# A change to a kernel

A Trainium2 kernel in Tile for eight cores. Each change is traced through the code before it is run; then its result is given, and at the end why.

## The inputs

From the reference program:

~~~python
D_MODEL = 1024
BATCH = 1
SEQ = 256
DEPTH = 2
GRID_W = 64
CTX_LEN = 256
EPS = 1e-6
GLA_HEADS = 4
GLA_DV = D_MODEL // 2 // GLA_HEADS
GLA_DK = GLA_DV // 2
GLA_RANK = 16
GLA_NORMALIZER = 16.0
GLA_CHUNK = 64
CONV_CH = D_MODEL // 2
CONV_WIDTH = 31
ATT_HEAD_DIM = 128
ATT_HEADS = D_MODEL // ATT_HEAD_DIM
ATT_KV_HEADS = max(1, ATT_HEADS // 4)
ATT_BLOCK = 128
ROPE_THETA = 10000.0
MOE_GROUPS = 4
MOE_EXPERTS_PER_GROUP = 4
MOE_EXPERTS = MOE_GROUPS * MOE_EXPERTS_PER_GROUP
MOE_TOP_K = 2
MOE_HIDDEN = D_MODEL // 2
N_EVEN = (DEPTH + 1) // 2
N_ODD = DEPTH // 2
EVEN_SPLITS = [GLA_HEADS * GLA_DK, GLA_HEADS * GLA_DK, GLA_HEADS * GLA_DV, GLA_HEADS * GLA_DV,
               GLA_RANK, GLA_RANK, CONV_CH, CONV_CH]
EVEN_IN = int(sum(EVEN_SPLITS))
EVEN_MIX = GLA_HEADS * GLA_DV + CONV_CH
ODD_IN = (ATT_HEADS + 2 * ATT_KV_HEADS) * ATT_HEAD_DIM
ODD_MIX = ATT_HEADS * ATT_HEAD_DIM
kernel_name = "hybrid_gla_conv_gqa_hmoe_dit"
~~~

The reference program's inputs, by name, type and shape, before any split over the cores:

~~~text
x: bfloat16 [1, 256, 1024]
c: bfloat16 [1, 1024]
ctx: bfloat16 [1, 256, 1024]
c_ctx: bfloat16 [1024]
ada_w: bfloat16 [2, 1024, 6144]
ada_b: bfloat16 [2, 6144]
even_w_in: bfloat16 [1, 1024, 2592]
even_dec_w_f: bfloat16 [1, 16, 256]
even_dec_b_f: bfloat16 [1, 256]
even_dec_w_b: bfloat16 [1, 16, 256]
even_dec_b_b: bfloat16 [1, 256]
even_gla_norm_g: bfloat16 [1, 128]
even_conv_w: bfloat16 [1, 31, 1, 512]
even_conv_b: bfloat16 [1, 512]
even_conv_norm_g: bfloat16 [1, 512]
even_conv_norm_b: bfloat16 [1, 512]
even_w_out: bfloat16 [1, 1024, 1024]
odd_w_in: bfloat16 [1, 1024, 1536]
odd_q_norm_g: bfloat16 [1, 128]
odd_k_norm_g: bfloat16 [1, 128]
odd_w_out: bfloat16 [1, 1024, 1024]
moe_w_group: bfloat16 [2, 1024, 4]
moe_b_group: bfloat16 [2, 4]
moe_w_router: bfloat16 [2, 1024, 4, 4]
moe_b_router: bfloat16 [2, 4, 4]
moe_w_gate: bfloat16 [2, 16, 1024, 512]
moe_w_up: bfloat16 [2, 16, 1024, 512]
moe_w_down: bfloat16 [2, 16, 512, 1024]
final_norm_g: bfloat16 [1024]
~~~

## The kernel

This version passes the check below. Parts that the changes do not touch are left out, as marked.

~~~python
from concourse import mybir
import concourse.bass as bass
import numpy as np
from contextlib import ExitStack
import ml_dtypes
G = [list(range(8))]
A = mybir.AluOpType
F = mybir.ActivationFunctionType
X = mybir.AxisListType.X
bf = mybir.dt.bfloat16
f32 = mybir.dt.float32
hf = mybir.dt.float16
ALL = ("core_a", "core_b", "hbm")
HD = ("core_a", "core_b")
EPS = 1e-6
def dump(nc, name, ap):
    pass
def input_shard_spec():
    return {
        "c": (None, ALL),
        "c_ctx": (ALL,),
        "ada_w": (None, ALL, None),
# ... lines 23 to 35 left out
    same = (i[:, None] // 64) == (i[None, :] // 64)
# ... lines 37 to 54 left out
def rope_table():
    t = np.arange(256)
    inv = 10000.0 ** (-np.arange(32) / 32.0)
    ang = np.concatenate([(t // 64)[:, None] * inv, (t % 64)[:, None] * inv], axis=1)
    cos2 = np.repeat(np.cos(ang), 2, axis=1)
    s = np.sin(ang)
    sin2 = np.stack([-s, s], axis=-1).reshape(256, 128)
    return np.concatenate([cos2, sin2], axis=1).astype(np.float32)
def kernel(tc, ins, outs):
    nc = tc.nc
    V, S, P, T = nc.vector, nc.scalar, nc.gpsimd, nc.tensor
# ... lines 66 to 68 left out
    with tc.sbuf_pool(name="sb", bufs=1) as sb, tc.psum_pool(name="ps", bufs=1) as psp, ExitStack() as stack:
        early = stack.enter_context(tc.sbuf_pool(name="early", bufs=1))
        cur = [early]
        def st(shape, dt=bf, name=None):
            return cur[0].tile(shape, dt, name=name)
        def pt_(shape, dt=bf, name=None):
            return sb.tile(shape, dt, name=name)
        def ps32(name="p"):
            return psp.tile([128, 512], f32, name=name, tag="bank", bufs=8)
        def psbf(name="pt", dt=bf):
            return psp.tile([128, 1024], dt, name=name, tag="bank", bufs=8)
        last = {"act": None, "table": None}
        def after(inst, dep, kind=mybir.DependencyClass.NoSync):
            tc.add_manual_dep(inst.ins, dep.ins.name, mybir.DependencyInfo(kind, mybir.DependencyReason.DATA), reason="order")
        def table(name):
            i = S.preload_act_table_set(name)
            if last["act"] is not None:
                after(i, last["act"])
            last["table"] = i
        def act(o, i, f, **kw):
            r = S.activation(o, i, f, **kw)
            if last["table"] is not None:
                after(r, last["table"])
            last["act"] = r
            return r
# ... lines 94 to 98 left out
        wd = pt_([128, 2, 4, 1024], name="wd")
        adaw = (ada0[:], wd[:].rearrange("p e f n -> p (e f n)")[:, 0:6144])
        xin = st([128, 4, 1024], name="xin")
        vr = st([96, 128], name="vr")
# ... lines 103 to 113 left out
        def wsl(dst, start, n, eng=None):
            return nc.sync.dma_start(out=dst, in_=win[:, bass.ds(start, n)].rearrange("(k p) n -> p k n", p=128))
# ... lines 116 to 121 left out
        for t in range(4):
            nc.sync.dma_start(out=xin[:, t], in_=ins["ctx" if t < 2 else "x"][0, 128 * (t % 2):128 * (t % 2) + 128, :])
        nc.scalar.dma_start(out=adaw[0][:, 0:2048], in_=ins["ada_w"][0, :, 0:2048])
        cw = st([32, 128], name="cw")
        nc.sync.dma_start(out=cst[:, 0:128], in_=cdram[:, 0:128])
# ... lines 127 to 141 left out
        def big(o, i, behind=None):
            d = nc.sync.dma_start(out=o, in_=i)
            if len(bulk) >= depth[0]:
                after(d, bulk[-depth[0]], mybir.DependencyClass.Sync)
            if behind is not None:
                after(d, behind, mybir.DependencyClass.Sync)
            bulk.append(d)
        def wcol(dst, start):
            big(dst, win[:, bass.ds(start, 64)].rearrange("(k p) n -> p k n", p=128))
        wcol(wv[:], 512 + 64 * pid)
        wcol(wk[:, :, 0:64], 256 + 64 * hd)
        wcol(wq[:, :, 0:64], 64 * hd)
        wcol(wrc[:, :, 2, :], 2080 + 64 * pid)
        wcol(wrc[:, :, 1, :], 1568 + 64 * pid)
        wcol(wrc[:, :, 0, :], 1024 + 64 * pid)
        depth[0] = 2
        big(adaw[0][:, 2048:4096], ins["ada_w"][0, :, 2048:4096])
        big(adaw[0][:, 4096:6144], ins["ada_w"][0, :, 4096:6144])
        for q in range(3):
            big(adaw[1][:, 2048 * q:2048 * q + 2048], ins["ada_w"][1, :, 2048 * q:2048 * q + 2048])
        fn8 = st([8, 128], name="fn8")
        nc.sync.dma_start(out=fn8[:], in_=ins["final_norm_g"][:].rearrange("(r f) -> r f", f=128))
        xo = st([64, 1024], name="xo")
        nc.sync.dma_start(out=xo[0:32, :], in_=ins["ctx"][0, bass.ds(pid * 32, 32), :])
        nc.sync.dma_start(out=xo[32:64, :], in_=ins["x"][0, bass.ds(pid * 32, 32), :])
        v4 = st([128, 3, 4], name="v4")
        nc.sync.dma_start(out=v4[:, 1, :], in_=ins["even_conv_norm_g"][0].rearrange("(q j) -> q j", j=4))
        nc.sync.dma_start(out=v4[:, 2, :], in_=ins["even_conv_norm_b"][0].rearrange("(q j) -> q j", j=4))
        for r in range(4):
            nc.sync.dma_start(out=v4[32 * r:32 * r + 32, 0, :], in_=ins["even_gla_norm_g"][0].rearrange("(q j) -> q j", j=4))
        wout = pt_([128, 2, 4, 1024], name="wout")
        for h in range(2):
            for j in range(2):
                big(wout[:, h, 2 * j:2 * j + 2], ins["even_w_out"][0].rearrange("(h q j) n -> q h j n", h=2, j=4)[:, h, 2 * j:2 * j + 2])
        rw = pt_([128, 2, 8, 20], name="rw")
        rb = pt_([1, 2, 20], name="rb")
        for l in range(2):
            nc.sync.dma_start(out=rw[:, l, :, 0:4], in_=ins["moe_w_group"][l].rearrange("(k p) n -> p k n", p=128))
            nc.sync.dma_start(out=rw[:, l, :, 4:20], in_=ins["moe_w_router"][l].rearrange("(k p) g e -> p k (g e)", p=128))
        nc.sync.dma_start(out=rb[0:1, :, 0:4], in_=ins["moe_b_group"][:, :].unsqueeze(0))
        nc.sync.dma_start(out=rb[0:1, :, 4:20], in_=ins["moe_b_router"][:, :, :].rearrange("l g e -> l (g e)").unsqueeze(0))
        def down_weights(l, wd, behind=None, part=slice(0, 4)):
            for h, e in [(h, e) for h in range(2) for e in range(2)][part]:
                big(wd[:, e, 2 * h:2 * h + 2], ins["moe_w_down"][l, e].rearrange("(k p) n -> p k n", p=128)[:, 2 * h:2 * h + 2], behind=behind)
        def moe_weights(l, mk, tiles, behind=None, part=slice(0, 8)):
            wg, wu = tiles
            for e, h, w_, nm in [(e, h, w_, nm) for e in range(2) for h in range(2) for w_, nm in ((wg, "gate"), (wu, "up"))][part]:
                ks = slice(4 * h, 4 * h + 4)
                big(w_[:, e, ks], ins["moe_w_" + nm][l, e].rearrange("(k p) n -> p k n", p=128)[:, ks], behind=behind)
        mw0 = tuple(pt_([128, 2, 8, 512], name=n_ + "0") for n_ in ("wg", "wu"))
        moe_weights(0, None, mw0, part=slice(0, 2))
        owin = pt_([128, 8, 1536], name="owin")
        ropet = nc.inline_tensor(rope_table(), name="ropet")
        rope = pt_([128, 256], f32, name="rope")
        V.memset(rope[64:96, 0:128], 1.0)
        V.memset(rope[64:96, 128:256], 0.0)
        for j in (0, 1, 3):
            nc.sync.dma_start(out=rope[32 * j:32 * j + 32, :], in_=ropet[bass.ds(pid * 32, 32), :])
        gqk0 = pt_([128, 128], name="gqk0")
        nc.sync.dma_start(out=gqk0[0:64, :], in_=ins["odd_q_norm_g"][:, :].broadcast_to([64, 128]))
        nc.sync.dma_start(out=gqk0[64:128, :], in_=ins["odd_k_norm_g"][:, :].broadcast_to([64, 128]))
        iot = pt_([128, 64], f32, name="iot")
        iotd = nc.inline_tensor(np.tile(np.arange(64, dtype=np.float32) - 1000.0, (128, 1)), name="iotd")
        nc.sync.dma_start(out=iot[:], in_=iotd[:, :])
        wup = pt_([128, 256], name="wup")
        V.memset(wup[:], 0.0)
        eps = pt_([128, 1], f32, name="eps")
        V.memset(eps[:], EPS)
        onef = pt_([1, 128], f32, name="onef")
        V.memset(onef[:], 1.0)
        sel2 = pt_([2, 64], f32, name="sel2")
        P.tensor_copy(sel2[:], cst[0:2, 896:960])
        identh = pt_([128, 128], hf, name="identh")
        V.tensor_copy(identh[:], ident)
        def tt(o, a, b, op, eng=None):
            return (eng or V).tensor_tensor(o, a, b, op)
        def rstd_from(dst, src, scale):
            act(dst, src, F.Ln, scale=scale, bias=eps[0:dst.shape[0], :])
            act(dst, dst, F.Exp, scale=-0.5)
        def log_sigmoid(o, i, tmp, behind=None):
            r = act(tmp, i, F.Abs)
            if behind is not None:
                after(r, behind)
            act(tmp, tmp, F.Exp, scale=-1.0)
            act(tmp, tmp, F.Ln, bias=1.0)
            return V.scalar_tensor_tensor(o, i, 0.0, tmp, A.min, A.subtract)
        def sigmoid(o, i, behind=None):
            log_sigmoid(o, i, o, behind)
            act(o, o, F.Exp)
        def collective(dst, srcs, kind, pat, dsts=None, **kw):
            with tc.collective(replica_groups=G, shared_outs=[dst], sems=1) as cc:
                (r,) = cc.sems
                inc = 0
                for d, s_ in zip(dsts or [dst], srcs):
                    inc += cc.remote_dma_broadcast_einops(d, s_, remote_sem=r, **{kind: pat}, **kw)
                cc.wait_inc(r, inc, acquire=[dst])
        def warm(n, behind=None):
            p = ps32()
            for i in range(n):
                m = T.matmul(p[:, 0:256], lhsT=wup[:, 0:128], rhs=wup[:], start=True, stop=True)
                if behind is not None and i == 0:
                    after(m, behind)
            return m
        th = st([128, 2], f32, name="th")
        act(th[:], c_sb[:], F.Exp, scale=-1.0)
        sc_ = st([128, 2], hf, name="silc")
        V.tensor_scalar(th[:], th[:], 1.0, None, A.add)
        V.reciprocal(th[:], th[:])
        tt(sc_[:], th[:], c_sb[:], A.mult)
        vrT = pt_([128, 96], f32, name="vrT")
        adab = vrT[:]
        def adabias():
            pv = psbf()
            T.transpose(pv[:, 0:96], vr[:], ident[0:96, 0:96])
            bias_copy.append(V.tensor_copy(vrT[:], pv[:, 0:96]))
        sent, bias_copy, m0r = [], [], []
        def mod_part(pieces, name):
# ... lines 259 to 261 left out
            for l, a, b in pieces:
                for q in range(a, b):
                    T.matmul(pm[:, 2 * j:2 * j + 2], lhsT=adaw[l][:, 128 * q:128 * q + 128], rhs=sc_[:], start=True, stop=True)
                    j += 1
            ms = st([128, 2 * n], f32, name=name + "s")
            sent.append(V.tensor_copy(ms[:], pm[:, 0:2 * n]))
            mg = st([128, 8, 2 * n], f32, name=name + "g")
            collective(mg[:], [ms[:]], "repeat", "R p f -> S p R f")
            adabias()
            mr = pt_([128, n, 2], f32, name=name)
            m0r.append(V.tensor_reduce(mr[:].rearrange("p n c -> p (n c)"), mg[:].rearrange("p r f -> p f r"), X, A.add))
            j = 0
            for l, a, b in pieces:
                tt(mr[:, j:j + b - a, :], mr[:, j:j + b - a, :], adab[:, 48 * l + a:48 * l + b].unsqueeze(2).broadcast_to([128, b - a, 2]), A.add)
                j += b - a
            return mr
        m0 = mod_part([(0, 0, 16)], "m0")
        m0l = V.tensor_scalar(m0[:, 8:16, :], m0[:, 8:16, :], 1.0, None, A.add)
        ss = st([128, 4], f32, name="ss")
        h0 = st([128, 8, 512], hf, name="h0")
# ... lines 282 to 300 left out
        wzT = st([32, 8, 128], name="wzT")
        S.copy(wzT[:].rearrange("p k f -> p (k f)"), pz[0:32, :])
        pv2 = psbf()
        taps = T.transpose(pv2[:, 0:32], cw[:], ident[0:32, 0:32])
# ... lines 305 to 311 left out
        def diags(n, eng):
            for _ in range(n):
                if eng is P:
                    diagd[1] -= 1
                t = diagd[1] if eng is P else diagd[0]
                if eng is V:
                    diagd[0] += 1
                d_ = eng.tensor_scalar(diag[:, t, :], ident, cwT[:, t:t + 1], None, A.mult)
                if eng is V:
                    after(d_, m0l)
# ... lines 322 to 326 left out
        def wdec(w2):
            pw = ps32()
            for k in range(4):
                m_ = T.matmul(pw[:, 128 * k:128 * k + 128], lhsT=wzT[:, 4 * w2 + k, :], rhs=dwb[:], start=True, stop=True)
                if w2 == 0 and k == 0:
                    after(m_, h0l[0])
            after((S.copy, V.tensor_copy)[w2](wvz[:, 4 * w2:4 * w2 + 4, 64:192], pw[:].rearrange("p (k f) -> p k f", k=4)), m0l)
        h0l = [None]
        def h0t(ks, h):
            b_ = psbf(dt=hf)
            for j, k in enumerate(ks):
                for t in range(2):
                    h0l[0] = T.transpose(b_[:, 256 * j + 128 * t:256 * j + 128 * t + 128], xn[:, 2 * h + t, 128 * k:128 * k + 128], identh[:])
            for j, k in enumerate(ks):
                c = slice(256 * j, 256 * j + 256)
                if h == 0:
                    act(h0[:, k, 0:256], b_[:, c], F.Identity, scale=m0[:, 8 + k, 0:1], bias=m0[:, k, 0:1])
                else:
                    V.tensor_scalar(h0[:, k, 256:512], b_[:, c], m0[:, 8 + k, 1:2], m0[:, k, 1:2], A.mult, A.add)
        KG = (range(0, 2), range(2, 5), range(5, 8))
        h0t(KG[0], 0)
# ... lines 348 to 360 left out
        for k, t in [(k, t) for k in range(8) for t in range(4)]:
            T.matmul(pvz[t // 2][:, t % 2, :], lhsT=h0[:, k, 128 * t:128 * t + 128], rhs=wvz[:, k, :], start=(k == 0 and t % 2 == 0), stop=False, skip_group_check=True)
            if k == 7:
                T.matmul(pvz[t // 2][:, t % 2, 64:192], lhsT=ones[0:1, :], rhs=decb[:], start=False, stop=True, skip_group_check=True)
        for h in range(2):
            V.tensor_copy(vt[:, 2 * h:2 * h + 2, :], pvz[h][:, :, 0:64])
        def chan(w):
            pp = ps32()
            for k in range(8):
                mi = T.matmul(pp[0:64, 0:256], lhsT=wrc[:, k, w, :], rhs=h0[:, k, 0:256], start=(k == 0), stop=(k == 7))
                if w == 2 and k == 0:
                    after(mi, taps)
                T.matmul(pp[64:128, 0:256], lhsT=wrc[:, k, w, :], rhs=h0[:, k, 256:512], start=(k == 0), stop=(k == 7))
            return pp
# ... lines 375 to 380 left out
        for h in range(2):
            a_ = az[:, 256 * h:256 * h + 256]
            a3 = a_.rearrange("p (t f) -> p t f", t=2)
            act(a3, pvz[h][:, :, 64:192], F.Abs)
            act(a_, a_, F.Exp, scale=-1.0)
            azl = act(a_, a_, F.Ln, bias=1.0)
            V.scalar_tensor_tensor(la[:, 2 * h:2 * h + 2, :], pvz[h][:, :, 64:192], 0.0, a3, A.min, A.subtract)
        pA = ps32()
        for t in range(4):
            T.matmul(pA[0:64, 128 * t:128 * t + 128], lhsT=la[:, t, 0:64], rhs=mskf, start=True, stop=True)
            T.matmul(pA[64:128, 128 * t:128 * t + 128], lhsT=la[:, t, 64:128], rhs=mskb, start=True, stop=True)
        pL = ps32()
        for t in range(4):
# ... lines 394 to 404 left out
        def qproj(ks):
            for k in ks:
                T.matmul(pq[:], lhsT=wq[:, k, :], rhs=h0[:, k, :], start=(k == 0), stop=(k == 7))
# ... lines 408 to 422 left out
        for t in range(4):
            for h in range(2):
                rr = slice(64 * h, 64 * h + 64)
                T.matmul(pU[h][:, 64 * t:64 * t + 64], lhsT=ktt[rr, t, :], rhs=vt[rr, t, :], start=True, stop=True)
        Us = zsb[:].rearrange("p t (h f) -> p (t h) f", h=2)
        for h in range(2):
# ... lines 429 to 431 left out
            for t in range(4):
                c = 2 * t + h
                s_ = 3 - c if c < 4 else 11 - c
                S.copy(Us[64:128, s_, :], pu[64:128, t, :])
        Ts = az[:].rearrange("p (s f) -> p s f", s=8)
        Ss = st([128, 8, 64], name="Ss")
# ... lines 438 to 441 left out
        for s_ in range(7):
            S.copy(Ss[0:64, s_ + 1, :], Ts[0:64, s_, :])
            ssl = P.tensor_copy(Ss[64:128, bo[s_ + 1], :], Ts[64:128, s_, :])
            if s_ < 6:
                V.scalar_tensor_tensor(Ts[:, s_ + 1, :], Ts[:, s_, :], eL[:, s_:s_ + 1], Us[:, s_ + 1, :], A.mult, A.add)
        patf, patb = ps32(), ps32()
        for t in range(4):
            c = slice(128 * t, 128 * t + 128)
            T.matmul(patf[:, c], lhsT=kt[0:64, c], rhs=qt[0:64, c], start=True, stop=True)
            T.matmul(patb[:, c], lhsT=kt[64:128, c], rhs=qt[64:128, c], start=True, stop=True)
        atf = st([128, 4, 128], hf, name="atf")
        atb = st([128, 4, 128], hf, name="atb")
        P.memset(atf[:], 0.0)
        P.memset(atb[:], 0.0)
        imsk = st([128, 2, 128], mybir.dt.uint16, name="imsk")
        after(V.tensor_copy(imsk[:].rearrange("p a b -> p (a b)"), cst[:, 128:384]), m0l)
        V.copy_predicated(atf[:], imsk[:, 0:1, :].broadcast_to([128, 4, 128]), patf[:].rearrange("p (t f) -> p t f", t=4))
        V.copy_predicated(atb[:], imsk[:, 1:2, :].broadcast_to([128, 4, 128]), patb[:].rearrange("p (t f) -> p t f", t=4))
        sg = st([128, 256], f32, name="sg")
        u = st([128, 286], hf, name="u")
        P.memset(u[:, 0:15], 0.0)
        P.memset(u[:, 271:286], 0.0)
        sigmoid(sg[:], pcg[:, 0:256], azl)
        tt(u[:, 15:271], pca[:, 0:256], sg[:], A.mult)
        tt(qs[:], qt[:].rearrange("p (c t) -> p c t", c=8), eL[:, 8:16].unsqueeze(2).broadcast_to(C8), A.mult)
        pr_ = chan(0)
        pc = ps32()
        def taps_of(ts):
            for t in ts:
                r_ = T.matmul(pc[:, 0:256], lhsT=diag[:, t, :], rhs=u[:, t:t + 256], start=(t == 0), stop=(t == 30))
            return r_
        cl = taps_of(range(14))
        po = ps32()
        PO = [(r, i, slice(64 * r, 64 * r + 64), slice(128 * i, 128 * i + 128), 2 * r + i) for r in range(2) for i in range(2)]
        for r, i, rr, c, t in PO:
            m_ = T.matmul(po[rr, c], lhsT=vt[:, t, :], rhs=atf[:, t, :], start=(i == 0), stop=False, skip_group_check=True)
            if t == 0:
                after(m_, cl)
            T.matmul(po[rr, c], lhsT=vt[:, t, :], rhs=atb[:, t, :], start=False, stop=False, skip_group_check=True)
        rsil = st([128, 256], f32, name="rsil")
        rg = st([128, 8, 32], hf, name="rg")
        sigmoid(rsil[:], pr_[:, 0:256])
        tt(rg[:].rearrange("p s t -> p (s t)"), pr_[:, 0:256], rsil[:], A.mult)
        taps_of(range(14, 31))
        cv = st([128, 8, 32], hf, name="cv")
        act(cv[:].rearrange("p s t -> p (s t)"), pc[:, 0:256], F.Identity, bias=convb)
        rgo, cvo, oo = (pt_([128, 4, 64], hf, name=n_) for n_ in ("rgo", "cvo", "oo"))
        def to_owner(cc, q_, d_, src):
            return sum(cc.remote_dma_broadcast_einops(d_[:, :, 32 * h:32 * h + 32], src[64 * h:64 * h + 64], remote_sem=cc.sems[q_],
                       rearrange="R (p j) S f -> S (R p) j f", sizes={"j": 4}, strict_dest=False) for h in range(2))
        for r, i, rr, c, t in PO:
            for h in range(2):
                ch = 2 * t + h
                T.matmul(po[rr, 128 * i + 64 * h:128 * i + 64 * h + 64], lhsT=Ss[:, ch, :], rhs=qs[:, ch, :], start=False, stop=(h == 1), skip_group_check=True)
        osb = st([128, 8, 32], hf, name="osb")
        V.tensor_copy(osb[:].rearrange("p s t -> p (s t)"), po[:, 0:256])
        dump(nc, "osb", osb[:])
        pmm = ps32()
        for j_ in range(80):
            l_, q_ = (j_ + 16) // 48, (j_ + 16) % 48
            T.matmul(pmm[:, 2 * j_:2 * j_ + 2], lhsT=adaw[l_][:, 128 * q_:128 * q_ + 128], rhs=sc_[:], start=True, stop=True)
        msm = st([128, 160], f32, name="msm")
        S.copy(msm[:], pmm[:, 0:160])
        mg = st([128, 8, 160], f32, name="mg")
        with tc.collective(replica_groups=G, shared_outs=[rgo[:], cvo[:], oo[:], mg[:]], sems=4) as cc:
            i1, i0, i2 = to_owner(cc, 1, rgo, rg), to_owner(cc, 0, cvo, cv), to_owner(cc, 2, oo, osb)
            i3 = cc.remote_dma_broadcast_einops(mg[:], msm[:], remote_sem=cc.sems[3], repeat="R p f -> S p R f")
            cc.wait_inc(cc.sems[0], i0, acquire=[cvo[:]])
            cc.wait_inc(cc.sems[1], i1, acquire=[rgo[:]])
            cc.wait_inc(cc.sems[2], i2, acquire=[oo[:]])
            cc.wait_inc(cc.sems[3], i3, acquire=[mg[:]])
        xT = pt_([128, 8, 64], f32, name="xT")
        pt = psbf()
        for k in range(8):
            T.transpose(pt[:, 64 * k:64 * k + 64], xo[:, 128 * k:128 * k + 128], ident[0:64, 0:64])
        xtc = S.copy(xT[:].rearrange("p k t -> p (k t)"), pt[:, 0:512])
        N4 = [128, 4, 64]
        v4f = pt_([128, 3, 4], f32, name="v4f")
        after(S.copy(v4f[:], v4[:]), xtc)
        glag, cng, cnb = v4f[:, 0, :], v4f[:, 1, :], v4f[:, 2, :]
        csq = st(N4, name="csq")
        tt(csq[:], cvo[:], cvo[:], A.mult)
        pcs = ps32()
        for j in range(4):
            T.matmul(pcs[:, 0:64], lhsT=ones, rhs=cvo[:, j, :], start=(j == 0), stop=(j == 3))
        for j in range(4):
            csl = T.matmul(pcs[:, 64:128], lhsT=ones, rhs=csq[:, j, :], start=(j == 0), stop=(j == 3))
        rgg = st(N4, hf, name="rgg")
        tt(rgg[:], rgo[:], glag.unsqueeze(2).broadcast_to(N4), A.mult)
        dump(nc, "oo", oo[:])
        def bc32(a):
            return a.unsqueeze(3).broadcast_to([128, a.shape[1], a.shape[2], 32])
        def v4d(a):
            return a.rearrange("p k (c t) -> p k c t", t=32)
        def shift_rows(sh, l, name, behind=None):
            n = 32 * sh.shape[2]
            rwf = pt_([128, 8, 20], f32, name=name + "rw")
            after(P.tensor_copy(rwf[:], rw[:, l]), ssl)
            rbf = pt_([1, 20], f32, name=name + "rb")
            after(P.tensor_copy(rbf[:], rb[:, l, :]), ssl)
            pl = ps32()
            C = n // 32
            for k in range(8):
                m_ = T.matmul(pl[0:C, 0:20], lhsT=sh[:, k, :], rhs=rwf[:, k, :], start=(k == 0), stop=False)
                if k == 0 and behind is not None:
                    after(m_, behind)
            T.matmul(pl[0:C, 0:20], lhsT=onef[:, 0:C], rhs=rbf[:], start=False, stop=True)
            l2 = pt_([C, 20], f32, name=name + "l2")
            S.copy(l2[:], pl[0:C, 0:20])
            T.matmul(pl[0:n, 32:52], lhsT=sel2[0:C, 0:n], rhs=l2[:], start=True, stop=True)
            base = pt_([n, 20], f32, name=name + "base")
            V.tensor_copy(base[:], pl[0:n, 32:52])
            sh16 = st([128, 8, n], bf, name=name + "sh")
            P.tensor_copy(v4d(sh16[:]), bc32(sh))
            psh = psbf()
            for k in range(8):
                m_ = T.transpose(psh[0:n, 128 * k:128 * k + 128], sh16[:, k, :], ident)
                if k == 0 and behind is not None:
                    after(m_, behind)
            shr = pt_([n, 1024], bf, name=name + "sr")
            S.copy(shr[:, 0:512], psh[0:n, 0:512])
            V.tensor_copy(shr[:, 512:1024], psh[0:n, 512:1024])
            return shr, rwf, base
        mix = pt_([128, 2, 4, 64], hf, name="mix")
        mu = st([128, 64], hf, name="mu")
        V.tensor_scalar(mu[:], pcs[:, 0:64], 1.0 / 512, None, A.mult)
        mu2 = st([128, 64], f32, name="mu2")
        tt(mu2[:], mu[:], mu[:], A.mult)
        var = st([128, 64], f32, name="var")
        vari = V.scalar_tensor_tensor(var[:], pcs[:, 64:128], 1.0 / 512, mu2[:], A.mult, A.subtract)
        mm = pt_([128, 80, 2], f32, name="mm")
        landed_mods = [None]
        def mods(a_, b_, plus, behind):
            r = V.tensor_reduce(mm[:, a_:b_].rearrange("p n c -> p (n c)"), mg[:, :, 2 * a_:2 * b_].rearrange("p r f -> p f r"), X, A.add)
            if behind is not None:
                after(r, behind)
            landed_mods[0] = r
            l_ = tt(mm[:, a_:b_], mm[:, a_:b_], adab[:, 16 + a_:16 + b_].unsqueeze(2).broadcast_to([128, b_ - a_, 2]), A.add)
            for q in plus:
                l_ = V.tensor_scalar(mm[:, 8 * q:8 * q + 8, :], mm[:, 8 * q:8 * q + 8, :], 1.0, None, A.add)
            return l_
        lrs = st([128, 64], hf, name="lrs")
        act(var[:], var[:], F.Ln, bias=eps[:])
        act(lrs[:], var[:], F.Exp, scale=-0.5)
        t2 = st(N4, hf, name="t2")
        t2c = st(N4, hf, name="t2c")
        tt(t2[:], cvo[:], mu[:].unsqueeze(1).broadcast_to(N4), A.subtract)
        after(tt(t2[:], t2[:], lrs[:].unsqueeze(1).broadcast_to(N4), A.mult), mods(0, 24, (2,), vari))
        moe_weights(0, None, mw0, landed_mods[0], slice(2, 8))
        for j in range(4):
            V.tensor_scalar(t2[:, j, :], t2[:, j, :], cng[:, j:j + 1], cnb[:, j:j + 1], A.mult, A.add)
        V.tensor_scalar(t2c[:], t2[:], -40.0, None, A.max)
        t3 = st(N4, f32, name="t3")
        t4 = st(N4, hf, name="t4")
        act(t3[:], t2c[:], F.Exp, scale=-1.0)
        act(t3[:], t3[:], F.Ln, bias=1.0)
        act(t4[:], t3[:], F.Exp, scale=-1.0)
        tt(mix[:, 1], t2[:], t4[:], A.mult)
        osq = st(N4, name="osq")
        tt(osq[:], oo[:], oo[:], A.mult)
        pss = ps32()
        for j in range(4):
            T.matmul(pss[:, 0:64], lhsT=b32, rhs=osq[:, j, :], start=(j == 0), stop=(j == 3))
        ors = st([128, 64], hf, name="ors")
        orl = st([128, 64], f32, name="orl")
        act(orl[:], pss[:, 0:64], F.Ln, scale=1.0 / 128, bias=eps[:])
        act(ors[:], orl[:], F.Exp, scale=-0.5)
        t1 = st(N4, hf, name="t1")
        tt(t1[:], oo[:], rgg[:], A.mult)
        tt(mix[:, 0], t1[:], ors[:].unsqueeze(1).broadcast_to(N4), A.mult)
        g1, sh2, sc2, g2, sh1b, sc1b, g1b, sh2b, sc2b, g2b = (mm[:, 8 * i:8 * i + 8, :] for i in range(10))
        sr0 = shift_rows(sh2, 0, "s0")
        pouts = []
        for q in range(2):
            pouts.append((4 * q, 4 * q + 4, ps32()))
        for m_ in (0, 1):
            for k0, _, pout in pouts:
                for d in range(4):
                    for i in range(4):
                        T.matmul(pout[:, 64 * d:64 * d + 64], lhsT=wout[:, m_, i, 128 * (k0 + d):128 * (k0 + d) + 128], rhs=mix[:, m_, i, :],
                                 start=(m_ == 0 and d == 0 and i == 0), stop=(m_ == 1 and i == 3), skip_group_check=True)
        def owin_load(k, behind):
            big(owin[:, k:k + 2], ins["odd_w_in"][0].rearrange("(k p) n -> p k n", p=128)[:, k:k + 2], behind=behind)
        pouts = [(a_, b_, p_[:, 0:256]) for a_, b_, p_ in pouts]
        x1l = [None]
        def add_mod(xold, parts, g, sc, name, bf_=True):
            n = xold.shape[2]
            xn_ = pt_([128, 8, n], f32, name=name + "x")
            am = pt_([128, 8, n], f32, name=name + "a")
            if bf_:
                amb = pt_([128, 8, n], bf, name=name + "ab")
            sq = pt_([128, 8, n], bf, name=name + "q")
            for k0, k1, y in parts:
                ks = slice(k0, k1)
                tt(v4d(xn_[:, ks]), y.rearrange("p (k c t) -> p k c t", k=k1 - k0, t=32), bc32(g[:, ks]), A.mult)
                tt(xn_[:, ks], xn_[:, ks], xold[:, ks], A.add)
                act(sq[:, ks], xn_[:, ks], F.Square)
            for k0, k1, y in parts:
                ks = slice(k0, k1)
                if sc is not None:
                    x1l[0] = tt(v4d(am[:, ks]), v4d(xn_[:, ks]), bc32(sc[:, ks]), A.mult)
                    if bf_:
                        S.copy(amb[:, ks], am[:, ks])
                else:
                    tt(am[:, ks], xn_[:, ks], fng[:, ks].unsqueeze(2).broadcast_to([128, k1 - k0, n]), A.mult)
# ... lines 647 to 651 left out
            for k in range(8):
                m_ = T.matmul(pm[:, 0:n], lhsT=ones, rhs=sq[:, k, :], start=(k == 0), stop=(k == 7))
            if sc is not None:
                warm(8, m_)
            r = pt_([128, n], f32, name=name + "r")
            rstd_from(r[:], pm[:, 0:n], 1.0 / 1024)
            return xn_, am, sq, r
        def modulated(am, r, sh, dt, name):
            n = am.shape[2]
            o = st([128, 8, n], dt, name=name)
            for q in range(2):
                ks = slice(4 * q, 4 * q + 4)
                tt(am[:, ks], am[:, ks], r[:].unsqueeze(1).broadcast_to([128, 4, n]), A.mult)
                if len(sh.shape) == 3 and sh.shape[2] == n:
                    tt(o[:, ks], am[:, ks], sh[:, ks], A.add)
                else:
                    tt(v4d(o[:, ks]), v4d(am[:, ks]), bc32(sh[:, ks]), A.add)
            return o
        summed = [None]
        def moe(am, sq, amb, shr, mw, name, late_loads=None, ahead=None):
# ... lines 672 to 674 left out
            J = n // 16
# ... lines 676 to 689 left out
            lg = sm([20], "lg")
            V.scalar_tensor_tensor(lg[:], pl[0:n, 0:20], rt[:], base[:], A.mult, A.add)
            ngm = sm([1], "gm")
            V.tensor_reduce(ngm[:], lg[:, 0:4], X, A.max, negate=True)
            ge, gs = sm([4], "ge"), sm([1], "gs")
            act(ge[:], lg[:, 0:4], F.Exp, bias=ngm[:], accum_out=gs[:])
            pen = sm([4], "pen")
            V.tensor_scalar(pen[:], lg[:, 0:4], ngm[:], 0.0, A.add, A.is_lt)
            el = sm([4, 4], "el")
            V.scalar_tensor_tensor(el[:], pen[:].unsqueeze(2).broadcast_to([n, 4, 4]), -1e30, lg[:, 4:20].rearrange("p (g e) -> p g e", g=4), A.mult, A.add)
            elf = el[:].rearrange("p g e -> p (g e)")
            top = sm([8], "top")
# ... lines 702 to 706 left out
            act(ex[:], elf, F.Exp, bias=nt0[:])
            hri = V.scalar_tensor_tensor(hr[:, 0:512], pth[0][0:n, 0:512], rt[:], shh[:, 0:512], A.mult, A.add)
            V.scalar_tensor_tensor(c1[:], elf, top[:, 1:2], ex[:], A.is_ge, A.mult, accum_out=es[:])
            V.reciprocal(es[:], es[:])
            ci = V.tensor_scalar(c2[:], c1[:], es[:], gs[:], A.mult, A.mult)
            after(hri, nti)
            after(tt(hr[:, 512:1024], hr[:, 512:1024], shh[:, 512:1024], A.add), ci)
            halls = [st([128, J, 512], name=name + "ha%d" % q) for q in range(2)]
            call = st([128, J, 2], name=name + "ca")
            with tc.collective(replica_groups=G, shared_outs=[call[:]] + [h_[:] for h_ in halls], sems=3) as cc:
                i2 = cc.remote_dma_broadcast_einops(call[:], c2[:].rearrange("p (s e) -> p s e", s=8), remote_sem=cc.sems[2],
                                                    rearrange="R (j p) S e -> S (R p) j e", sizes={"j": J}, strict_dest=False)
                i1 = [cc.remote_dma_broadcast_einops(halls[q][:], hr[:, 512 * q:512 * q + 512], remote_sem=cc.sems[q], repeat="R (j p) f -> S (R p) j f",
                                                     sizes={"j": J}, strict_dest=False) for q in range(2)]
                cc.wait_inc(cc.sems[2], i2, acquire=[call[:]])
                for q in range(2):
                    cc.wait_inc(cc.sems[q], i1[q], acquire=[halls[q][:]])
            if ahead is not None:
                ahead(ci)
# ... lines 726 to 732 left out
            prk = ps32()
            T.matmul(prk[:, 64:64 + 2 * J], lhsT=ones, rhs=msk[:].rearrange("p j e -> p (j e)"), start=True, stop=True)
            prki = T.matmul(prk[:, 0:2 * J], lhsT=rkm, rhs=msk[:].rearrange("p j e -> p (j e)"), start=True, stop=True)
            rk = st([128, J, 2], f32, name=name + "rk")
            V.tensor_copy(rk[:].rearrange("p j e -> p (j e)"), prk[:, 0:2 * J])
# ... lines 738 to 744 left out
            PS = [128, J, 2, 64]
# ... lines 746 to 751 left out
            for q in range(2):
                for j in range(J):
                    pg = ps32()
                    for k in range(4):
                        T.matmul(pg[:, 128 * k:128 * k + 128], lhsT=halls[q][:, j, 128 * k:128 * k + 128], rhs=pj[:, j].rearrange("p e s -> p (e s)"), start=True, stop=True)
                    pgus.append(pg)
                    src = pg[:].rearrange("p (k e s) -> p k e s", k=4, e=2)
                    (V.tensor_copy if c % 2 else S.copy)(xg[:, 4 * q:4 * q + 4, :, j, :], src)
                    c += 1
            pw = ps32()
            for j in range(J):
                for e in range(2):
                    T.matmul(pw[64 * e:64 * e + 64, j:j + 1], lhsT=pj[:, j, e, :], rhs=wts[:, j, e:e + 1], start=True, stop=True)
            ws = st([128, J], f32, name=name + "ws")
            V.tensor_copy(ws[:], pw[:, 0:J])
# ... lines 767 to 771 left out
            NS = J * 64
            pgus = pgus[-3:]
            shp = []
            for e in range(2):
                cnt = nc.values_load(mosti[:, e:e + 1], engines=[mybir.EngineType.PE], min_val=1, max_val=64)
                reg = T.shape_register(e)
                shp.append((reg, T.move_shape([reg], [[(1, cnt), (64, J)]])))
            hT = st([128, 2, 4, NS], name=name + "hT")
            for e in range(2):
                for f in range(4):
                    pgu = pgus[(4 * e + f) % 3]
                    for w_, o in ((wg, 0), (wu, NS)):
                        for k in range(8):
                            m_ = T.matmul(pgu[:, o:o + NS].shape_from_register(shp[e][0]), lhsT=w_[:, e, k, 128 * f:128 * f + 128],
                                          rhs=xg[:, k, e].rearrange("p j s -> p (j s)").shape_from_register(shp[e][0]), start=(k == 0), stop=(k == 7))
                            after(m_, shp[e][1])
                    sg_ = cur[0].tile([128, NS], f32, name=name + "sg", tag="sg" + name, bufs=2)
                    act(sg_[:], pgu[:, 0:NS], F.Silu)
# ... lines 790 to 805 left out
            for q in range(2):
                for j in range(J):
                    pz = ps32()
                    for k in range(4):
                        T.matmul(pz[:, 128 * k:128 * k + 128], lhsT=ysl[:, j, 512 * q + 128 * k:512 * q + 128 * k + 128], rhs=pjT[:, j, :], start=True, stop=True)
                    src = pz[:].rearrange("p (k s t) -> p k s t", k=4, s=8)
                    if c % 2:
                        V.tensor_copy(ysv[:, 4 * q:4 * q + 4, :, j, :], src)
                    else:
                        S.copy(ysv[:, 4 * q:4 * q + 4, :, j, :], src)
                    c += 1
            pjx = pj[:].rearrange("p j e s -> p j (e s)")
            rkx = st([128, J, 2], f32, name=name + "rx")
            sgx = sg_
            def more(base, W):
                G_ = 64 // W
                B = J // G_
                pv_ = pjx.rearrange("p j (e g s) -> p j e g s", e=2, g=G_)
                N_ = J * W
# ... lines 825 to 829 left out
                for j in range(J):
                    for q in range(2):
                        pg = ps32()
                        for k in range(4):
                            T.matmul(pg[:, 2 * W * k:2 * W * k + 2 * W], lhsT=halls[q][:, j, 128 * k:128 * k + 128], rhs=pv_[:, j, :, j % G_, :], start=True, stop=True)
                        V.tensor_copy(xgx[:, 4 * q:4 * q + 4, :, j, :], pg[:, 0:8 * W].rearrange("p (k e s) -> p k e s", k=4, e=2))
                pw = ps32()
# ... lines 837 to 853 left out
                for b in range(B):
# ... lines 855 to 861 left out
                    for k in range(8):
                        pz = ps32()
                        T.matmul(pz[:, 0:n_], lhsT=ysl[:, b, 128 * k:128 * k + 128], rhs=pjT[:, G_ * b:G_ * b + G_].rearrange("p j t -> p (j t)"), start=True, stop=True)
                        yk = ysv[:, k, :, G_ * b:G_ * b + G_, :]
                        tt(yk, yk, pz[:, 0:n_].rearrange("p (j s t) -> p s j t", j=G_, s=8), A.add)
            nmost = nc.values_load(mosti[:, 2:3], engines=[mybir.EngineType.PE, mybir.EngineType.DVE, mybir.EngineType.Activation], min_val=0, max_val=128)
            W0 = 64 // J
            with tc.If(nmost > 64):
                more(64, W0)
                with tc.If(nmost > 64 + W0):
                    more(64 + W0, 64 if J == 4 else W0)
            warm(6)
            yrs = [st([128, 8, 4, n], name=name + "yr%d" % q) for q in range(2)]
            with tc.collective(replica_groups=G, shared_outs=[y_[:] for y_ in yrs], sems=2) as cc:
                incs = [cc.remote_dma_broadcast_einops(yrs[q][:], ys[:, :, 4 * q:4 * q + 4, :], remote_sem=cc.sems[q], rearrange="R p S k f -> S p R k f") for q in range(2)]
                for q in range(2):
                    cc.wait_inc(cc.sems[q], incs[q], acquire=[yrs[q][:]])
            parts = []
            for q in range(2):
                pys = ps32()
                for r_ in range(8):
                    summed[0] = T.matmul(pys[:, 0:4 * n], lhsT=ident, rhs=yrs[q][:, r_].rearrange("p k f -> p (k f)"), start=(r_ == 0), stop=(r_ == 7))
                parts.append((4 * q, 4 * q + 4, pys[:, 0:4 * n]))
            return parts
        x1, am1, sq1, r1 = add_mod(xT[:], pouts, g1, sc2, "x1")
# ... lines 887 to 897 left out
        def loads1(landed):
            down_weights(0, wd, landed)
            for k in (0, 2, 4, 6):
                owin_load(k, landed)
            for k in range(0, 8, 2):
                big(owout[:, k:k + 2], ins["odd_w_out"][0].rearrange("(k p) n -> p k n", p=128)[:, k:k + 2])
        def scoped(nm, fn):
            with tc.sbuf_pool(name=nm, bufs=1, reuse_waits="tile") as p:
                cur[0] = p
                r = fn()
            cur[0] = late
            return r
        lat = slice(1, 2)
        sr1 = []
        def moe0():
            parts = moe(am1, sq1, r1, sr0, mw0, "e", late_loads=loads1, ahead=lambda c_: sr1.extend(shift_rows(sh2b[:, :, lat], 1, "s1", c_)))
            return add_mod(x1[:], parts, g2, sc1b, "x2", False)
        x2, am2_, sq2, r2 = scoped("moe0", moe0)
        moe_weights(1, None, mw1, summed[0], slice(0, 4))
        dump(nc, "x2", x2[:])
        def attention():
            h1 = modulated(am2_, r2, sh1b, hf, "h1")
            pab = [ps32(), ps32()]
            for q in range(2):
                for k in range(8):
                    for c, toks, col in ((0, slice(32, 64), 0), (32, slice(32, 64), 512), (64, slice(0, 32), 1024), (96, slice(32, 64), 1024)):
                        T.matmul(pab[q][c:c + 32, 0:256], lhsT=h1[:, k, toks], rhs=owin[:, k, col + 256 * q:col + 256 * q + 256], start=(k == 0), stop=(k == 7), tile_position=(0, c))
            gqk = st([128, 128], f32, name="gqk")
# ... lines 926 to 969 left out
            with tc.collective(replica_groups=G, shared_outs=[vall[:], kall[:]], sems=2) as cc:
                ra, rb_ = cc.sems
                i2 = cc.remote_dma_broadcast_einops(kall[:], kT[:], remote_sem=rb_, repeat="R p k f -> S p R k f")
                i1 = cc.remote_dma_broadcast_einops(vall[:], vsend[64:128], remote_sem=ra, repeat="R (j p) f -> S (R p) j f", sizes={"j": 4}, strict_dest=False)
                cc.wait_inc(rb_, i2, acquire=[kall[:]])
                cc.wait_inc(ra, i1, acquire=[vall[:]])
            oT = st([128, 8, 32], hf, name="oT")
            psc = [ps32(), ps32()]
# ... lines 978 to 1013 left out
        def moe1():
# ... lines 1015 to 1027 left out
            with tc.collective(replica_groups=G, shared_outs=[f_[:] for f_ in falls], sems=2) as cc:
                incs = [cc.remote_dma_broadcast_einops(falls[q][:], fo[q][:], remote_sem=cc.sems[q], repeat="R p f -> S p R f") for q in range(2)]
                for q in range(2):
                    cc.wait_inc(cc.sems[q], incs[q], acquire=[falls[q][:]])
            for q in range(2):
                nc.sync.dma_start(out=ov[:, :, 512 * q:512 * q + 512], in_=falls[q][:])
        scoped("moe1", moe1)
~~~

## The check

Each version is built for the chip and then run in the instruction-level simulator with its race detector on. The run must end, and the outputs must be finite and agree with the reference within bounds. A version can fail by a data race, a semaphore race, a deadlock, NaN or inf, wrong values, a read of memory that it has not written, or a refusal by the build. The simulator fills memory that was never written with NaN and refuses most reads of bytes that still belong to an earlier tile. Tile gives a tile its slot at its first write; tiles of one tag take their slots in the order in which the code first writes them, while other ready work may be reordered; a deadlock over slots is found when the kernel is built.

## Change 1, to the kernel above

~~~diff
--- before.py
+++ after.py
@@ -189,7 +189,7 @@
                 ks = slice(4 * h, 4 * h + 4)
                 big(w_[:, e, ks], ins["moe_w_" + nm][l, e].rearrange("(k p) n -> p k n", p=128)[:, ks], behind=behind)
         mw0 = tuple(pt_([128, 2, 8, 512], name=n_ + "0") for n_ in ("wg", "wu"))
-        moe_weights(0, None, mw0, part=slice(0, 2))
+        moe_weights(0, None, mw0, part=slice(0, 1))
         owin = pt_([128, 8, 1536], name="owin")
         ropet = nc.inline_tensor(rope_table(), name="ropet")
         rope = pt_([128, 256], f32, name="rope")
@@ -496,20 +496,23 @@
         osb = st([128, 8, 32], hf, name="osb")
         V.tensor_copy(osb[:].rearrange("p s t -> p (s t)"), po[:, 0:256])
         dump(nc, "osb", osb[:])
-        pmm = ps32()
-        for j_ in range(80):
-            l_, q_ = (j_ + 16) // 48, (j_ + 16) % 48
-            T.matmul(pmm[:, 2 * j_:2 * j_ + 2], lhsT=adaw[l_][:, 128 * q_:128 * q_ + 128], rhs=sc_[:], start=True, stop=True)
-        msm = st([128, 160], f32, name="msm")
-        S.copy(msm[:], pmm[:, 0:160])
-        mg = st([128, 8, 160], f32, name="mg")
-        with tc.collective(replica_groups=G, shared_outs=[rgo[:], cvo[:], oo[:], mg[:]], sems=4) as cc:
+        mparts = []
+        for a_, b_ in ((0, 24), (24, 80)):
+            pmm = ps32()
+            for j_ in range(a_, b_):
+                l_, q_ = (j_ + 16) // 48, (j_ + 16) % 48
+                T.matmul(pmm[:, 2 * (j_ - a_):2 * (j_ - a_) + 2], lhsT=adaw[l_][:, 128 * q_:128 * q_ + 128], rhs=sc_[:], start=True, stop=True)
+            msm = st([128, 2 * (b_ - a_)], f32, name="msm%d" % a_)
+            S.copy(msm[:], pmm[:, 0:2 * (b_ - a_)])
+            mparts.append((msm, st([128, 8, 2 * (b_ - a_)], f32, name="mg%d" % a_)))
+        with tc.collective(replica_groups=G, shared_outs=[rgo[:], cvo[:], oo[:]] + [g_[:] for _, g_ in mparts], sems=5) as cc:
             i1, i0, i2 = to_owner(cc, 1, rgo, rg), to_owner(cc, 0, cvo, cv), to_owner(cc, 2, oo, osb)
-            i3 = cc.remote_dma_broadcast_einops(mg[:], msm[:], remote_sem=cc.sems[3], repeat="R p f -> S p R f")
+            i3 = [cc.remote_dma_broadcast_einops(g_[:], m_[:], remote_sem=cc.sems[3 + q_], repeat="R p f -> S p R f") for q_, (m_, g_) in enumerate(mparts)]
             cc.wait_inc(cc.sems[0], i0, acquire=[cvo[:]])
             cc.wait_inc(cc.sems[1], i1, acquire=[rgo[:]])
             cc.wait_inc(cc.sems[2], i2, acquire=[oo[:]])
-            cc.wait_inc(cc.sems[3], i3, acquire=[mg[:]])
+            for q_, (_, g_) in enumerate(mparts):
+                cc.wait_inc(cc.sems[3 + q_], i3[q_], acquire=[g_[:]])
         xT = pt_([128, 8, 64], f32, name="xT")
         pt = psbf()
         for k in range(8):
@@ -520,7 +523,7 @@
         after(S.copy(v4f[:], v4[:]), xtc)
         glag, cng, cnb = v4f[:, 0, :], v4f[:, 1, :], v4f[:, 2, :]
         csq = st(N4, name="csq")
-        tt(csq[:], cvo[:], cvo[:], A.mult)
+        csqi = tt(csq[:], cvo[:], cvo[:], A.mult)
         pcs = ps32()
         for j in range(4):
             T.matmul(pcs[:, 0:64], lhsT=ones, rhs=cvo[:, j, :], start=(j == 0), stop=(j == 3))
@@ -572,7 +575,7 @@
         mm = pt_([128, 80, 2], f32, name="mm")
         landed_mods = [None]
         def mods(a_, b_, plus, behind):
-            r = V.tensor_reduce(mm[:, a_:b_].rearrange("p n c -> p (n c)"), mg[:, :, 2 * a_:2 * b_].rearrange("p r f -> p f r"), X, A.add)
+            r = V.tensor_reduce(mm[:, a_:b_].rearrange("p n c -> p (n c)"), mparts[a_ > 0][1][:].rearrange("p r f -> p f r"), X, A.add)
             if behind is not None:
                 after(r, behind)
             landed_mods[0] = r
@@ -587,7 +590,7 @@
         t2c = st(N4, hf, name="t2c")
         tt(t2[:], cvo[:], mu[:].unsqueeze(1).broadcast_to(N4), A.subtract)
         after(tt(t2[:], t2[:], lrs[:].unsqueeze(1).broadcast_to(N4), A.mult), mods(0, 24, (2,), vari))
-        moe_weights(0, None, mw0, landed_mods[0], slice(2, 8))
+        moe_weights(0, None, mw0, csqi, slice(1, 8))
         for j in range(4):
             V.tensor_scalar(t2[:, j, :], t2[:, j, :], cng[:, j:j + 1], cnb[:, j:j + 1], A.mult, A.add)
         V.tensor_scalar(t2c[:], t2[:], -40.0, None, A.max)
~~~

### Trace

1. Hunks in order.
 (a) `moe_weights(0, None, mw0, part=slice(0, 1))`: the early load of `mw0` falls from two pieces to one.
 (b) One `pmm`/`msm`/`mg` becomes two of each, for ranges (0, 24) and (24, 80). This takes one more tile of PSUM tag "bank" (8 slots). Names are `msm0`, `msm24`, `mg0`, `mg24`. The collective has `sems=5` and six shared outputs.
 (c) `csqi` names the existing `csq` multiply.
 (d) `mods` reads `mparts[a_ > 0][1]` whole, in place of a slice of `mg`.
 (e) The remaining `mw0` pieces, `slice(1, 8)`, now wait on `csqi` instead of `landed_mods[0]`.

2. Does every piece of `mw0` still get written once? The list runs e, then h, then (gate, up), so it has 2*2*2 = 8 entries. Entry 0 is (e0, h0, gate) and entry 1 is (e0, h0, up). Entry 4 is (e1, h0, gate) and entry 7 is (e1, h1, up). Early slice 0:1 gives entry 0, and slice 1:8 gives 1 to 7. Before, these were 0:2 and 2:8. The union is 0 to 7 with no overlap. Piece 1 moves later, but its write precedes `moe(...)` in program order, so Tile's tracking orders the matmuls on `w_[:, e, k, ...]` behind it. Coverage is complete.

3. Matmul indices of the split. For j_=0: (16)//48=0, q=16, columns 0:2 of the first `pmm`. For j_=23: l=0, q=39, columns 46:48. In the second tile, j_=24 gives l=0, q=40, columns 0:2; j_=31 gives q=47, columns 14:16; j_=32 gives l=1, q=0, columns 16:18; j_=79 gives l=1, q=47, columns 110:112. The copies take `pmm[:, 0:48]` and `pmm[:, 0:112]`, exactly the columns written. Each matmul is a single group with start and stop, so no open sum can lose its bits when another `start` clears the bank. The Trainium skill's PSUM page says a clear touches bits only and leaves the data, so earlier columns survive.

4. Bank rules: could `S.copy` of the first `pmm` collide with TensorE writing the second? They are two live tiles, each a full 2 KiB bank (512 fp32), hence in different banks. The PSUM page puts a collision on the same bank and quadrant only. Within a tile the copy waits for all its matmuls through Tile's tracking. No collision arises here.

5. Could one more bank tile block the slots? Nearby tiles in order are `pr_`, `pc`, `po`, `pmm`, `pmm`, `pt`, `pcs`, then `pl` and `psh` of `shift_rows`, `pss` before those, and the two `pouts`. `pr_` ends at the `rg` multiply, `pc` at the `cv` activation, and `po` at the `osb` copy, all written before the first `pmm`. The first `pmm` ends at its copy, which needs only matmuls already listed; the same holds for the second. `patf` and `patb` end at `copy_predicated`, `pca` and `pcg` at `u` and `sg`. When the second `pmm` is first written, no older tile waits for something later in the code. So the extra tile delays at most and closes no cycle.

6. SBUF. `msm` was 160*4 = 640 bytes per partition and is now 192 + 448 = 640. `mg` was 8*160*4 = 5120 and is now 1536 + 3584 = 5120. Any growth is padding of small tiles. The total cannot be formed, because some allocations are left out.

7. Names in the loop: `st` is given explicit names by `"msm%d" % a_` and `"mg%d" % a_`, so tags differ (msm0, msm24, mg0, mg24). A shared default tag with `bufs=1` would have made the second wait for the first's release; different names avoid that. `mg` is also not confused with the `m0g` tile of `mod_part`.

8. The collective. `mparts` has two entries, so q_ is 0 and 1 and semaphores are 3 and 4; 0, 1 and 2 serve `cvo`, `rgo` and `oo`. With `sems=5`, the highest index 4 is valid. Each semaphore receives one buffer's increments: `i3[0]` for `mg0`, `i3[1]` for `mg24`. Could completions of one transfer satisfy the other's wait? The DMA page warns against two transfers in flight sharing one semaphore, and here each has its own. Only semaphore 2's `oo` sums two broadcasts, as before; the waits list the full count. Each wait acquires the buffer its semaphore covers. Both `mg` tiles are in `shared_outs`.

9. Shapes of the sends: `g_` is [128, 8, 48] or [128, 8, 112], `m_` is [128, 48] or [128, 112], under "R p f -> S p R f", with R the 8 cores. This matches. The comprehension's `m_` and `g_` stay local to it. DMA reads SBUF `msm`, not PSUM, so the rule that DMA cannot reach PSUM is kept.

10. `mods(0, 24, (2,), vari)`: `a_ > 0` is False, index 0, tile `mg0` as [128, 48, 8], reduced over the 8 ranks into `mm[:, 0:24]` flattened to 48. These agree. Another call must fill `mm[:, 24:80]`, since `g2` through `g2b` are read. It lies in an omitted part. A call (24, 80) reduces [128, 112, 8] into 56*2 = 112 and agrees; a finer division would not fit. The unseen call is not guessed at. The bias slice `adab[:, 16+a_:16+b_]` is unchanged.

11. Does `csqi` make a cycle? `csq` reads `cvo`, received with `i0` on semaphore 0. Its sender is `cv`, computed from inputs loaded early. The new sync DMAs depend on `csqi` and on `bulk[-2]`. For the first of them, `bulk` ends with the `wout` pieces and one `mw0` piece, none waiting on `csqi`. Nothing that leads to `cv`, `rg`, `osb` or `msm` on any core reads pieces 1 to 7 of `mw0`. Peers' sends therefore do not depend on this core's loads. The sync queue's earlier inputs, including all `adaw` pieces, are listed before these DMAs. No cycle.

12. Was the old wait protecting memory? Pieces write `mw0`, two persistent `pt_` tiles of its own; `adaw[1]` aliases `wd`, not `mw0`. Loads of `wd` in `loads1` use `landed`, set in an omitted place, and Tile tracks their overlap with the `adaw[1]` reads since it is a view of the same tile. `landed_mods[0]` is still assigned in `mods`. Loads may now overlap arrival of `mg24`; the bytes are disjoint and there is no transpose in these transfers, so the skill's transpose warning does not apply.

13. `csqi` is what `tt` returns, a VectorE instruction, and `after` takes such returns elsewhere, for instance `after(tt(...), mods(...))`. As the `behind` argument it uses a Sync dependency, so the DMA waits for completion. Legal.

14. Weighing. No fault was found in indices, slots, semaphores or dependencies. The riskiest new access is the whole-tile read of `mparts[a_ > 0][1]`: for the first range `cc.wait_inc(cc.sems[3 + q_], i3[q_], acquire=[g_[:]])` closes it, while the second range rests on the omitted call being (24, 80). The forecast is a pass, with residual doubt on that call and on tight space.

Verdict before the run: it passes the check (chance of passing: 85 in 100).

### Result

The version passed the check.

## Why change 1 passed

A near version deadlocked:

~~~text
concourse.bass_interp.DeadlockException: Deadlock detected!
Tile mg_770 (needed by I-771, InstRemoteDMABroadcastHostgenTriggerAnt from kernel.py::508) is waiting for a slot of tag 'mg' (without tag= or offset=, a tile's tag is its name) of pool 'early' (bufs=1); all of that tag's slots are held by mg_710.
Tile msm_768 (needed by I-769, InstTensorCopy from kernel.py::506) is waiting for a slot of tag 'msm' (without tag= or offset=, a tile's tag is its name) of pool 'early' (bufs=1); all of that tag's slots are held by msm_708.
If the tiles on a line above must be live at the same time, raise bufs= for their tag or give some of them another tag.
[cut]
~~~

From that version to this one:

~~~diff
--- before.py
+++ after.py
@@ -503,7 +503,7 @@
                 l_, q_ = (j_ + 16) // 48, (j_ + 16) % 48
                 T.matmul(pmm[:, 2 * (j_ - a_):2 * (j_ - a_) + 2], lhsT=adaw[l_][:, 128 * q_:128 * q_ + 128], rhs=sc_[:], start=True, stop=True)
-            msm = st([128, 2 * (b_ - a_)], f32, name="msm")
+            msm = st([128, 2 * (b_ - a_)], f32, name="msm%d" % a_)
             S.copy(msm[:], pmm[:, 0:2 * (b_ - a_)])
-            mparts.append((msm, st([128, 8, 2 * (b_ - a_)], f32, name="mg")))
+            mparts.append((msm, st([128, 8, 2 * (b_ - a_)], f32, name="mg%d" % a_)))
         with tc.collective(replica_groups=G, shared_outs=[rgo[:], cvo[:], oo[:]] + [g_[:] for _, g_ in mparts], sems=5) as cc:
             i1, i0, i2 = to_owner(cc, 1, rgo, rg), to_owner(cc, 0, cvo, cv), to_owner(cc, 2, oo, osb)
~~~

Two tiles must be live at once, and separate tags allow it. The loop `for a_, b_ in ((0, 24), (24, 80))` makes a source and a landing tile twice, and one `tc.collective` block after it sends both sources. Pool `early` has `bufs=1`, so each tag has one slot. With `name="msm%d" % a_` and `name="mg%d" % a_` the tags are msm0, msm24, mg0 and mg24.

The near version differs only there: `name="msm"` and `name="mg"`. Its message gives the rule, that without tag= or offset= a tile's tag is its name, and the result: mg_770 waits for the slot held by mg_710, and msm_768 for the one held by msm_708. Both first tiles are still needed at the collective. It is a deadlock over slots found at build, so nothing reaches a chip.

The other risks close too. Semaphores 3 and 4 each announce one buffer under `sems=5`. `cc.wait_inc` executes nothing by default; through `acquire=[g_[:]]` it makes this core's later reads of that tile wait for the pushes. `slice(0, 1)` and `slice(1, 8)` cover all eight pieces of `mw0` once.

The trace in hindsight. The forecast was right. Step 7 decided it: it named the one-slot wait that distinct names avoid.

Step 1 is false in "six shared outputs": `shared_outs` lists `rgo`, `cvo`, `oo` and the two landing tiles, which makes five.

Step 8 is false in "Only semaphore 2's `oo` sums two broadcasts": `to_owner` sums over `for h in range(2)` for `rgo`, `cvo` and `oo`, so semaphores 0, 1 and 2 each sum two.

Step 11 is false in "The sync queue's earlier inputs, including all `adaw` pieces": `adaw[0][:, 0:2048]` is loaded by `nc.scalar.dma_start`; five of the six pieces go on sync.

Step 10 rested on a left-out second `mods` call, and step 6 could not total SBUF. The pass settles both doubts for the build and simulator; the call's exact text stays unprinted.

To carry over. When one tile is split into several made in a loop and sent together in one collective, check that each gets its own tag or enough `bufs`, because an untagged tile's tag is its name.
